# A change to a kernel

A Trainium2 kernel in raw Bass. Each change is traced through the code before it is run; then its result is given, and at the end why.

## The inputs

From the reference program:

~~~python
D_MODEL = 2048
BATCH = 1
SEQ = 256
DEPTH = 1
CTX_LEN = 256
GRID_W = 64
MIX_WIDTH = D_MODEL
MLSTM_HEAD_DIM = 128
MLSTM_HEADS = (MIX_WIDTH // 2) // MLSTM_HEAD_DIM
MLSTM_WIDTH = MLSTM_HEADS * MLSTM_HEAD_DIM
MLSTM_CHUNK = 128
DIFF_V_DIM = 128
DIFF_QK_DIM = DIFF_V_DIM // 2
DIFF_HEADS = (MIX_WIDTH - MLSTM_WIDTH) // DIFF_V_DIM
DIFF_WIDTH = DIFF_HEADS * DIFF_V_DIM
ROPE_FREQS = DIFF_QK_DIM // 4
ROPE_BASE = 10000.0
Q_BLOCK = 128
D_FF = 5632
CONV_W = 3
N_MOD = 6
EPS = 1e-6
OFF_MQ = 0
OFF_MK = MLSTM_WIDTH
OFF_MV = 2 * MLSTM_WIDTH
OFF_MO = 3 * MLSTM_WIDTH
OFF_MG = 4 * MLSTM_WIDTH
OFF_DQ = OFF_MG + 4 * MLSTM_HEADS
OFF_DK = OFF_DQ + DIFF_HEADS * 2 * DIFF_QK_DIM
OFF_DV = OFF_DK + DIFF_HEADS * 2 * DIFF_QK_DIM
IN_COLS = OFF_DV + DIFF_WIDTH
DEPTH_2 = 2
ROPE_THETA = 10000.0
GQA_HEADS = 8
GQA_KV_HEADS = 2
GQA_GROUP = GQA_HEADS // GQA_KV_HEADS
GQA_HEAD_DIM = 128
GQA_WIDTH = GQA_HEADS * GQA_HEAD_DIM
MLA_HEADS = 8
MLA_NOPE_DIM = 128
MLA_ROPE_DIM = 64
def setup_inputs(seed=0):
    out = dict(first_inputs(seed))
    for name, value in second_inputs(seed + 1).items():
        if name != "x":
            out[name + "_2"] = value
    return out
def setup_inputs(seed=0):
    import zlib
    import numpy as np
    out = dict(_drawn_inputs(seed))
    spreads = {}
    factors = {'g_pre_mix': 4.003,
     'g_post_mix': 3.4,
     'conv_qk_b': 8.0,
     'g_mlstm': 6.493,
     'lambda_q1': 8.0,
     'lambda_k1': 2.952,
     'lambda_q2': 2.944,
     'g_diff': 4.935,
     'g_pre_ffn': 2.818,
     'g_post_ffn': 3.78,
     'conv_ffn_b': 7.447,
     'ctx_2': 4.299,
     'b_ada_2': 8.0,
     'norm_g_2': 8.0,
     'q_gain_2': 8.0,
     'k_gain_2': 8.0,
     'cq_gain_2': 8.0,
     'ckv_gain_2': 8.0,
     'w_uq_2': 3.735,
     'final_g_2': 2.911}
    for name, (base, spread) in spreads.items():
        noise = np.random.default_rng([zlib.crc32(name.encode()), seed]).standard_normal(out[name].shape)
        drawn = base * np.exp(spread * noise) if base else spread * noise
        out[name] = __import__('jax').numpy.asarray(drawn.astype(out[name].dtype))
    for name, factor in factors.items():
        out[name] = (out[name] * factor).astype(out[name].dtype)
    return out
~~~

## The kernel

This version passes the check below. Parts that the changes do not touch are left out, as marked.

~~~python
import math
from contextlib import ExitStack
import numpy as np
import concourse.bass as bass
from concourse import mybir
F32 = mybir.dt.float32
F32R = mybir.dt.float32r
I32 = mybir.dt.int32
ACT = mybir.ActivationFunctionType
ALU = mybir.AluOpType
AX_X = mybir.AxisListType.X
P = 128
D = 2048
KT = D // P
LAT_TILES = (0, 1)
ALL_TILES = (0, 1, 2, 3)
CTX_TILES = (2, 3)
TOK = 4 * P
HEADS = 8
# ... lines 20 to 28 left out
RAW_SLOTS = 7
SPLIT_SLOTS = 4
MOD_COLS = 3
MOD_ROWS = 32 * MOD_COLS + 1
# ... lines 33 to 37 left out
TURN_AFTER = 2
LEAD = 4
LAM_INIT = 0.8 - 0.6 * math.exp(-0.0)
C_IDENT, C_TRIU, C_TRIL = 0, 128, 256
# ... lines 42 to 67 left out
        for at, n in ((C_GROPE, 32), (C_MROPE, 16)):
# ... lines 69 to 76 left out
class Group:
    def __init__(self, kind, w, ktiles, col, width, tiles, lhs, act, dve, pe=None, pool=None, store=None):
        self.kind, self.w, self.ktiles, self.col, self.width = kind, w, ktiles, col, width
        self.tiles, self.lhs = tiles, lhs
        self.act, self.dve, self.pe, self.pool, self.store = act, dve, pe, pool, store
        self.n_units = ktiles if kind == "F" else (ktiles + UNIT_K - 1) // UNIT_K
        self.units = []
        self.slots = []
        self.fmas = []
        self.both, self.fma, self.prefill = 0, None, None
        self.w_row, self.turn_rows, self.copy_rows = None, None, None
        self.turn_at = 0
        self.late = False
        self.rows = None
        self.fill_at = 0
        self.init_at = 0
        self.bank = 0
        self.number = None
        self.leave_after = LEAVE_AFTER
        self.leave_units = None
# ... lines 97 to 102 stand in the diff
        self.plains = {}
        self.banks_from = None
        self.sums_from = None
def leave_step(steps, at, g):
# ... lines 107 to 110 left out
class Phase:
    def __init__(self, steps, side, first, then, hooks):
        self.steps = steps
        self.hooks = hooks
# ... lines 115 to 118 left out
        self.early = 0
        self.ready = None
# ... lines 121 to 130 left out
        for at, (g, j) in enumerate(steps):
            if j == g.n_units - 1:
                turn = g.turn_at if g.kind == "F" else min(at + TURN_AFTER, end)
                leave = min(turn + SUM_LEAVE_AFTER, end) if g.kind == "F" else leave_step(steps, at, g)
# ... lines 135 to 141 stand in the diff
                    self.row_leaves.setdefault(leave, []).append(g)
                if g.store is not None:
                    self.stores.setdefault(min(leave + 1, end), []).append(g)
                if g.prefill is not None:
                    self.prefills.setdefault(g.fill_at, []).append(g)
            if j == 0 and g.pool is not None:
                self.inits.setdefault(g.init_at if g.kind == "F" else at, []).append(g)
def build(nc, A):
    ctx = ExitStack()
    with ctx:
        def sem(name):
            return ctx.enter_context(nc.semaphore(name))
        BASE = 16512
        KB = 1024
        S0 = BASE
        R0 = S0 + 14144
        H0 = R0 + 64 * KB
        W0 = H0 + 64 * KB
        SPARE = W0 + 64 * KB
        def place(name, shape, at, dt=F32):
            return nc.alloc_sbuf_tensor_at(name, shape, dt, offset=at)
        bank = ctx.enter_context(nc.psum_tensor("bank", [P, 8 * 512], F32))
        banks = [bank[:, 512 * i:512 * i + 512] for i in range(8)]
        at = [S0]
        def small(name, cols, dt=F32, rows=P):
# ... lines 167 to 170 left out
        vecT = small("vecT", 608)
# ... lines 172 to 176 left out
        tiny = small("tiny", 128)
# ... lines 178 to 180 left out
        ident = cst[:, C_IDENT:C_IDENT + P]
# ... lines 182 to 186 left out
        modv = mod[:, :].rearrange("p (v k c) -> p v k c", v=12, k=KT)
# ... lines 188 to 193 left out
        unit_used = sem("unit_used")
        plain_used = sem("plain_used")
        evac_act = sem("evac_act")
        evac_dve = sem("evac_dve")
# ... lines 198 to 205 left out
        sum_evac = sem("sum_evac")
# ... lines 207 to 221 left out
        second_squared = sem("second_squared")
        norm_res = sem("norm_res")
        res_out = sem("res_out")
        fin_out = sem("fin_out")
# ... lines 226 to 232 stand in the diff
        pool_order = sem("pool_order")
        lat_rs = sem("lat_rs")
        lat_tr = sem("lat_tr")
        lat_hi = sem("lat_hi")
# ... lines 237 to 245 left out
        norm_scale = sem("norm_scale")
# ... lines 247 to 291 left out
        def chain(eng, who, ins):
            counts[who] += 1
            ins.then_inc(order[who], 1)
            eng.wait_ge(order[who], counts[who])
# ... lines 296 to 299 left out
        program = []
        stage_count = [0]
        def stage(early=None, ready=None, fill=0, joined=False, **engines):
            stage_count[0] += 1
            program.append(("stage", (early, ready, fill, joined), engines))
        counted = {"main": 0, "slot": 0, "unit": 0, "fma": 0, "sum": 0, "group": 0, "mod": 0, "plain": 0, "rows": 0}
# ... lines 306 to 405 left out
        def rsqrt(dve, ms, y, t, scale):
            rsqrt_start(dve, ms, y, t, scale)
            rsqrt_steps(dve, ms, y, t, 2)
        def head_norms(dve, parts, stats, scratch, after=None):
# ... lines 410 to 490 left out
        V_GMIX, V_GFFN, V_NORM = 64, 80, (96, 112)
# ... lines 492 to 533 left out
        stage(early={"act": s0_act_loads}, pool=s0_pool, pe=s0_pe, act=s0_act, dve=s0_dve)
        neg_lam = lam[:, 5:6]
        tc = {"pe": 5, "act": 3, "dve": 6, "pool": 0}
        def step(who, n=1):
# ... lines 538 to 547 left out
                    def pool(e, i=i, col=col):
                        if i >= 2:
                            e.wait_ge(mod_out, i - 1)
                        e.dma_start(mrow[i % 2][32 * MOD_COLS:MOD_ROWS, :], b[:, col:col + 512]).then_inc(bias_landed[i % 2], 16)
                    def act(e, g, i=i):
                        if i >= 2:
                            e.wait_ge(mod_out, i - 1)
                        e.activation(mrow[i % 2][0:32 * MOD_COLS, :], banks[g.bank][0:32 * MOD_COLS, :], ACT.Copy).then_inc(row_ready, 1)
# ... lines 556 to 578 left out
        def sum_groups(w, b, pair, blk, vec=None, both=0, row=None, gain=None):
# ... lines 580 to 695 left out
            def pool(e):
                e.wait_ge(rows_stored, 16 * need)
                for i in range(n):
                    e.dma_start(dst[:, i, :], gate_rows[row + i:row + i + 1, :].broadcast_to([P, D])).then_inc(gate_landed, 16)
            return pool
        fill = {}
        n_seen = {"k": KT, "sq": 1, "res": 0}
        def join_hooks(steps, parts):
            hooks = {"pe": {}, "act": {}, "dve": {}, "pool": {}}
            for who, at, what in parts(lambda g, j: steps.index((g, j))):
                hooks[who].setdefault(at, []).append(what)
            return hooks
        def norm_join(group0, X, nt, z, tmp, hi, lo, gain, v_shift, v_scale, pre, late, spin):
            kb = n_seen["k"]
            n_seen["k"] += KT
            b0 = 4 - 4 * (counted["main"] % 2)
# ... lines 712 to 714 left out
            def scale_dve(q):
# ... lines 716 to 722 left out
            def late_scale(e):
                late.dve(e, late)
                e.wait_ge(sum_evac, late.number + 1)
                sc = modv[:, v_scale]
                g = vecT[:, gain:gain + KT].unsqueeze(2).broadcast_to([P, KT, 2])
                e.scalar_tensor_tensor(sc, sc, 1.0, g, ALU.add, ALU.mult).then_inc(norm_scale, 1)
# ... lines 729 to 738 left out
            def turn_pe(q):
# ... lines 740 to 748 left out
            scales = n_seen["scale"] = n_seen.get("scale", 0) + 1
            def affine_act(q):
                def act(e):
                    e.wait_ge(norm_scale, scales)
                    for k in (2 * q, 2 * q + 1):
# ... lines 754 to 756 left out
                        for a, b, c in segs:
                            last = e.activation(tmp[:, k % 4, a:b], banks[b0 + k % 4][:, a:b], ACT.Identity,
                                                bias=modv[:, v_shift, k, c:c + 1], scale=modv[:, v_scale, k, c:c + 1])
# ... lines 760 to 762 left out
                def pool(e):
                    k = 2 * q + 1
                    e.wait_ge(norm_aff, kb + k + 1)
                    e.tensor_copy(hi[:, k, 0:w], tmp[:, k % 4, 0:w]).then_inc(norm_hi, 1)
                return pool
            def split_dve(q):
                def dve(e):
                    for k in (2 * q, 2 * q + 1):
                        if k % 2:
                            e.wait_ge(norm_hi, (kb + k + 1) // 2)
                        else:
                            e.wait_ge(norm_aff, kb + k + 1)
                            chain(e, "dve", e.tensor_copy(hi[:, k, 0:w], tmp[:, k % 4, 0:w]))
                        e.tensor_tensor(lo[:, k, 0:w], tmp[:, k % 4, 0:w], hi[:, k, 0:w].bitcast(F32),
                                        ALU.subtract).then_inc(norm_split, 1)
                return dve
            def hooks(steps):
                def parts(at):
# ... lines 781 to 784 left out
                    for q in range(KT // 2):
# ... lines 786 to 788 left out
                        yield "pool", later, cast_pool(q)
                        yield "dve", later, split_dve(q)
                        if q + 2 < KT // 2:
                            yield "dve", later, scale_dve(q + 2)
                return join_hooks(steps, parts)
# ... lines 794 to 799 stand in the diff
            def pe(e, bank):
                e.wait_ge(lat_lo, n - 1)
                for t in range(len(tiles)):
                    mm = e.transpose(bank[:, P * t:P * t + P], X[:, t, P * k:P * k + P], ident)
                mm.then_inc(lat_tr, 1)
            def act(e, bank):
                e.wait_ge(lat_tr, n)
                e.activation(hi[:, k, 0:w], bank[:, 0:w], ACT.Copy, scale=vecT[:, scale + k:scale + k + 1]).then_inc(lat_hi, 1)
            def dve(e, bank):
                e.wait_ge(lat_hi, n)
                e.scalar_tensor_tensor(lo[:, k, 0:w], bank[:, 0:w], vecT[:, scale + k:scale + k + 1],
                                       hi[:, k, 0:w].bitcast(F32), ALU.mult, ALU.subtract).then_inc(lat_lo, 1)
            return pe, act, dve
        def rows_piece(X, hi, lo):
            n = n_seen["lat"] = n_seen.get("lat", 0) + 1
            def pe(e, bank):
                e.wait_ge(lat_lo, n - 1)
                for t in range(4):
                    mm = e.transpose(bank[:, P * t:P * t + P], X[:, t, :], ident)
                mm.then_inc(lat_tr, 1)
            def act(e, bank):
                e.wait_ge(lat_tr, n)
                e.activation(hi[:, :], bank[:, :], ACT.Copy).then_inc(lat_hi, 1)
            def dve(e, bank):
                e.wait_ge(lat_hi, n)
                e.tensor_tensor(lo[:, :], bank[:, :], hi[:, :].bitcast(F32), ALU.subtract).then_inc(lat_lo, 1)
            return pe, act, dve
        def turn_join(group0, X, tiles, hi, lo, order, held=0, more=None):
            base = n_seen.setdefault("cat", 0)
            n_seen["cat"] += KT
            nt = len(tiles)
            b0 = 4 - 4 * (counted["main"] % 2)
            w = P * nt
            def turn_pe(q):
# ... lines 834 to 845 left out
                def act(e):
                    for i in (2 * q, 2 * q + 1):
                        e.wait_ge(cat_tr, base + i + 1)
                        e.activation(hi[:, 2 * order[q] + i % 2, 0:w], banks[b0 + i % 4][:, 0:w], ACT.Copy).then_inc(cat_hi_done, 1)
# ... lines 850 to 858 left out
            def hooks(steps):
                def parts(at):
# ... lines 861 to 868 left out
            def ready(e, k):
                e.wait_ge(cat_lo_done, base + k + 1)
            def turned(e):
# ... lines 872 to 874 left out
            def act(e, g):
                for j, t in enumerate(g.tiles):
                    if j % 2 == 0:
                        last = e.activation(dst(t), banks[g.bank + j][:, 0:g.width], func)
                last.then_inc(evac_act, 1)
            return act
        def dve_copies(dst):
            def dve(e, g):
                for j, t in enumerate(g.tiles):
                    if j % 2 == 1:
                        last = e.tensor_copy(dst(t), banks[g.bank + j][:, 0:g.width])
                last.then_inc(evac_dve, 1)
# ... lines 887 to 890 left out
            def act(e, g):
                for j, t in enumerate(g.tiles):
                    last = e.activation(dst(t), banks[g.bank + j][:, 0:g.width], ACT.Copy)
                last.then_inc(evac_act, 1)
            def dve(e, g):
                e.sem_inc(evac_dve, 1)
            return Group("A", w, ktiles, col, width, tiles, lhs, act, dve)
        a_items, a_heads, a_kheads = [0], [0], [0]
        def attention(nheads, qtiles, key_tiles, comps, scale, q_of, k_of, v_of, out_of, bufs, group=1, pool=None, extra={}, ahead=0, probs_free=None):
# ... lines 900 to 1063 left out
            def pe(e, h):
                if h > 0:
                    e.wait_ge(a_qcopy, hb + h)
                for n in range(nq):
                    mm = e.transpose(q_bank[:, P * n:P * n + P], qr_of(h, n), ident)
                mm.then_inc(a_prep, 1)
# ... lines 1070 to 1136 left out
        def layer_attention(entry, qtiles, keys_of, queries, v_of, out_of, bufs, gates, gate_col, gates_out, extra={}, ahead=0, probs_free=None):
# ... lines 1138 to 1287 left out
        sums_l1 = [sum_groups(w_ada[1], b_ada[1:2, :], 1, blk, vec=9 + blk, both=1) for blk in range(2)]
# ... lines 1289 to 1295 left out
        QK = KT // 4
# ... lines 1297 to 1307 left out
            def dve(e):
                e.tensor_scalar(x1[:, t, :], x1[:, t, :], tiny[:, 56 + t:57 + t], None, ALU.mult).then_inc(norm_x, 1)
# ... lines 1310 to 1322 left out
            def act(e):
                e.wait_ge(norm_tr, k + 1)
                e.activation(xT[:, k, :], banks[2 + k % XB][:, :], ACT.Copy).then_inc(norm_copy[0], 1)
            return act
        def start_copy_dve(k):
            def dve(e):
                e.wait_ge(norm_tr, k + 1)
                e.tensor_copy(xT[:, k, :], banks[2 + k % XB][:, :]).then_inc(norm_copy[1], 1)
            return dve
        def start_scales(q):
            def dve(e):
                sc = modv[:, 1, QK * q:QK * q + QK, :]
                g = vecT[:, V_GMIX + QK * q:V_GMIX + QK * q + QK].unsqueeze(2).broadcast_to([P, QK, 2])
                e.wait_ge(mod_evac_dve, 2 * q + 2)
                e.scalar_tensor_tensor(sc, sc, 1.0, g, ALU.add, ALU.mult).then_inc(norm_mod, 1)
# ... lines 1338 to 1351 left out
            def pool(e):
                e.wait_ge(norm_aff, k + 1)
                e.tensor_copy(hT_hi[:, k, :], tmp1[:, k % 4, :]).then_inc(norm_hi, 1)
# ... lines 1355 to 1366 left out
            def pe(e):
                e.wait_ge(norm_split, k + 2)
# ... lines 1369 to 1377 left out
        gs = []
# ... lines 1379 to 1412 left out
        units = [unit for m in mods for unit in whole(m)]
# ... lines 1414 to 1424 left out
        hooks = {"pe": {}, "act": {}, "dve": {}, "pool": {}}
# ... lines 1426 to 1431 left out
        for at, k0, k1 in ((9, 0, 6), (12, 6, 12), (15, 12, 16)):
# ... lines 1433 to 1458 left out
        at = len(start) + 8
# ... lines 1460 to 1465 left out
        dq0.bank, dk0.bank = 2, 4
# ... lines 1467 to 1513 left out
            def act(e, g):
                ap(e, g)
                e.wait_ge(conv_in, 4 * n + 4)
                e.sem_inc(evac_act, 1)
# ... lines 1518 to 1544 left out
            def act(e, g):
                for j in (0, 2):
                    last = e.activation(mv[:, j, 4 * q:4 * q + 4, 0:HD],
                                        banks[g.bank + j][:, :].rearrange("p (h d) -> p h d", d=HD), ACT.Copy)
                last.then_inc(evac_act, 1)
            def dve(e, g):
                for j in (1, 3):
                    last = e.tensor_copy(mv[:, j, 4 * q:4 * q + 4, 0:HD],
                                         banks[g.bank + j][:, :].rearrange("p (h d) -> p h d", d=HD))
                last.then_inc(evac_dve, 1)
            return Group("A", w_in, KT, 2048 + 512 * q, 512, ALL_TILES, lhs1, act, dve)
        def act_only(dst, func):
            def act(e, g):
                for j, t in enumerate(g.tiles):
                    last = e.activation(dst(t), banks[g.bank + j][:, 0:g.width], func)
                last.then_inc(evac_act, 1)
            def dve(e, g):
                e.wait_ge(unit_used, g.units[-1] + 1)
                e.sem_inc(evac_dve, 1)
# ... lines 1564 to 1655 left out
            def dve(e):
                e.tensor_tensor(f[:, :, sh:P], a_[:, :, sh:P], a_[:, :, 0:P - sh], ALU.max)
                e.tensor_copy(f[:, :, 0:sh], a_[:, :, 0:sh])
                e.tensor_tensor(b[:, :, 0:P - sh], b_[:, :, 0:P - sh], b_[:, :, sh:P], ALU.max)
                chain(e, "dve", e.tensor_copy(b[:, :, P - sh:P], b_[:, :, P - sh:P]))
# ... lines 1661 to 1725 left out
            def pe(e):
                e.wait_ge(t_dve, g_dve + n)
# ... lines 1728 to 1942 left out
        stage(fill=SPLIT_SLOTS, pe=m_pe, act=m_act, pool=m_pool, dve=m_dve)
# ... lines 1944 to 1957 left out
            def pool(e):
                aux_dmas(e, [(X[:, 0:2, :], x_src.rearrange("(t p) d -> p t d", p=P))])
                gate_load(gate, row, 1, stored)(e)
# ... lines 1961 to 1980 left out
        def residual(last_group, u, X, out, junk, need, ctx_done=None):
# ... lines 1982 to 2010 left out
            def pool(e):
                e.wait_ge(norm_res, rb + 4)
                aux_dmas(e, [(x_spill.rearrange("(t p) d -> p t d", p=P), out[:, 0:2, :])])
# ... lines 2014 to 2050 left out
            def act(e, g):
                e.activation(out[:, 0, :], banks[g.bank][:, :], ACT.Copy).then_inc(evac_act, 1)
            def dve(e, g):
                e.tensor_copy(out[:, 1, :], banks[g.bank + 1][:, :]).then_inc(evac_dve, 1)
# ... lines 2055 to 2110 left out
        gs = []
# ... lines 2112 to 2132 left out
        def res2(e):
            e.wait_ge(prods, FF_TILES // 4)
            e.wait_ge(unit_used, gs_up[-1].units[-1] + 1)
# ... lines 2136 to 2138 left out
        def ctx_load(e):
            e.wait_ge(unit_used, gs_down[3].units[ctx_free - 1] + 1)
            e.dma_start(X3[:, 2:4, :], A["ctx_2"][0].rearrange("(t p) d -> p t d", p=P)).then_inc(ctx2_landed, 16)
        def ctx_squares(t):
            def act(e):
                e.wait_ge(ctx2_landed, 16)
                b = gs_down[3].bank
                for i in range(4):
                    chain(e, "act", e.activation(banks[b + 2 + i % 2][:, :], X3[:, 2 + t, 512 * i:512 * i + 512], ACT.Square,
                                                 accum_out=tiny[:, 12 + 4 * t + i:13 + 4 * t + i]))
                e.sem_inc(ctx_sq, 1)
# ... lines 2150 to 2153 left out
        def down_hooks(steps):
            def parts(at):
                yield "pool", at(gs_down[3], ctx_free), ctx_load
                yield "act", at(gs_down[3], ctx_free + 7), ctx_squares(0)
                yield "act", at(gs_down[3], ctx_free + 9), ctx_squares(1)
            return join_hooks(steps, parts)
        sums_l0[1][1].late = True
        gemms(gs_down, sums_l0[1], lead=12, tail=12, first=res2, hooks=down_hooks, ready=ready_prods, prev=gs_up[-2:], fill=3)
# ... lines 2162 to 2167 stand in the diff
            qt = LAT_TILES if last else ALL_TILES
            nq = len(qt)
            hi = place(tag + "_hT_hi", [P, KT, TOK], RA, F32R)
            lo = place(tag + "_hT_lo", [P, KT, TOK], RA + 32 * KB, F32R)
            tmp = place(tag + "_tmp", [P, 4, TOK], RB + 40 * KB)
# ... lines 2173 to 2189 left out
            def squares(e, g, stat, parts):
                n = len(g.tiles)
                for j in list(range(0, n, 2)) + list(range(1, n, 2)):
                    if j == 1:
                        e.wait_ge(evac_dve, g.number + 1)
# ... lines 2195 to 2218 left out
            gs = [Group("A", w, KT, 1024, 512, ALL_TILES, lhs, kv_act, kv_dve)]
# ... lines 2220 to 2226 left out
            for i, (c, dcol) in enumerate(((1536, 0), (2048, 512), (3648, 1024), (4160, 1536))):
                n = n_gst[0]
                n_gst[0] += 1
                def g_act(e, g, i=i, n=n):
# ... lines 2231 to 2234 left out
                    x_.then_inc(evac_act, 1)
                def g_dve(e, g):
                    e.wait_ge(unit_used, g.units[-1] + 1)
                    e.sem_inc(evac_dve, 1)
                def g_pool(e, g, n=n, dcol=dcol):
                    e.wait_ge(evac_act, g.number + 1)
# ... lines 2241 to 2251 left out
            def pre_pool(e):
                aux_dmas(e, [(qg[:, :], A["q_gain_2"][l:l + 1, :].broadcast_to([P, HD])),
                             (kg[:, :], A["k_gain_2"][l:l + 1, :].broadcast_to([P, HD]))])
            q_group, kr_group = gs[2], gs[5]
# ... lines 2256 to 2263 stand in the diff
                e.wait_ge(evac_act, q_group.number + 1)
                e.wait_ge(aux_landed, need)
                rsqrt_start(e, ms_h, y_h, t_h, 1.0 / HD)
            def heads_rsqrt_rest(e):
                rsqrt_steps(e, ms_h, y_h, t_h, 2)
            def heads_scale(heads, gain):
                def dve(e):
                    for x, y in heads:
                        last = e.scalar_tensor_tensor(x, x, y, gain, ALU.mult, ALU.mult)
                    chain(e, "dve", last)
# ... lines 2274 to 2277 left out
            def kr_rope(e):
                e.wait_ge(evac_act, kr_group.number + 1)
# ... lines 2280 to 2283 left out
            def lat_rsqrt(e):
                e.wait_ge(evac_act, kr_group.number + 1)
                chain(e, "dve", e.tensor_tensor(ms_l[:, nq:nl], ms_l[:, nq:nl], ckv_rest, ALU.add))
                rsqrt_start(e, ms_l, y_l, t_l, 1.0 / 512)
            def lat_rsqrt_rest(e):
                rsqrt_steps(e, ms_l, y_l, t_l, 2)
                e.sem_inc(lat_rs, 1)
# ... lines 2291 to 2300 left out
            def in_hooks(steps):
# ... lines 2302 to 2314 left out
                hook(hooks, "dve", main_units(steps, 3 + (2 * n if last else n), q_group), lambda e: e.sem_inc(heads_done, 1))
# ... lines 2316 to 2319 left out
                    hook(hooks, "act", main_units(steps, 3 + i // 2, kr_group), lat_scale(i, i + 2))
                hook(hooks, "act", len(steps), lat_done)
                return hooks
            n_gst_now = n_gst[0]
            def gates_stored(e):
# ... lines 2325 to 2331 stand in the diff
            pieces += [turn_piece(ckv, ALL_TILES, k_, ckT_hi, ckT_lo, V_CKV[l]) for k_ in range(4)]
            pieces.append(rows_piece(ckv_kr[:, :, 512:640], kr_hi, kr_lo))
            FIRST = 6 if last else 0
            keys_of = lambda t: ALL_TILES if t in LAT_TILES else CTX_TILES
            gates = place(tag + "_gates", [P, 2, nq, HD], R0 + 4 * KB * (RAW_SLOTS + 2 * SPLIT_SLOTS))
# ... lines 2337 to 2346 left out
            def first_head_pe(e):
                e.wait_ge(heads_done, n_heads)
                e.wait_ge(evac_act, in_before.number + 1)
                e.wait_ge(evac_dve, in_before.number + 1)
# ... lines 2351 to 2354 left out
            def first_head_dve(e):
                e.wait_ge(unit_used, in_last.units[-1] + 1)
# ... lines 2357 to 2377 left out
                def act(e, g):
                    for j in range(4):
                        last = e.activation(qn[:, h0 + j, :], banks[g.bank + j][:, 0:P * nq], ACT.Copy, scale=mla_scale)
                    last.then_inc(evac_act, 1)
                def dve(e, g):
                    e.sem_inc(evac_dve, 1)
# ... lines 2384 to 2395 left out
                def dve(e, g):
                    e.sem_inc(evac_dve, 1)
# ... lines 2398 to 2421 left out
            gs = [q_nope(0), q_nope(4), q_rope(), k_nope(0), k_nope(4), v_part(0, proj), v_part(4, proj)]
# ... lines 2423 to 2427 left out
            def qr_hooks(steps):
                hooks = {"pe": {}, "act": {}, "dve": {}, "pool": {}}
                parts = []
# ... lines 2431 to 2466 left out
            gate = place(tag + "_gate", [P, 1 if last else 2, D], RA + 32 * KB)
            n_gate = 1 if last else 2
            load_gate = gate_load(gate, 4 if last else 2, n_gate, rows_l1 if last else rows_l0)
            Xr = place(tag + "_Xr", [P, nq, D], RA)
            yt = place(tag + "_yt", [P, 512], RA + 48 * KB)
# ... lines 2472 to 2481 left out
            rj = place(tag + "_rj", [P, 512], RA + 52 * KB)
            zf = place("fin_z", [P, 2, D], RA + 16 * KB) if last else None
            FIN = 1280
            n_res = n_seen.setdefault("out", 0)
            n_seen["out"] += 4 * nq
            def res_act(i):
                def act(e, g):
                    for j, t in enumerate(g.tiles):
                        e.wait_ge(res_out, n_res + nq * i + j + 1)
                        chain(e, "act", e.activation(rj[:, :], Xr[:, t, 512 * i:512 * i + 512], ACT.Square,
                                                     accum_out=tiny[:, 4 * t + i:4 * t + i + 1]))
                    e.sem_inc(evac_act, 1)
                return act
            def res_dve(i):
                def dve(e, g):
# ... lines 2497 to 2500 left out
                    for j, t in enumerate(g.tiles):
                        chain(e, "dve", e.tensor_tensor(yt[:, :], banks[g.bank + j][:, :], gate[:, t // 2, c], ALU.mult))
                        e.tensor_tensor(Xr[:, t, c], Xr[:, t, c], yt[:, :], ALU.add).then_inc(res_out, 1)
                        e.wait_ge(res_out, n_res + nq * i + j + 1)
                    e.sem_inc(evac_dve, 1)
                return dve
            def last_act(e, g):
                for t in LAT_TILES:
                    e.wait_ge(res_out, n_res + 7 + t)
                    e.activation(rj[:, :], Xr[:, t, 1536:2048], ACT.Square, accum_out=tiny[:, 4 * t + 3:4 * t + 4]).then_inc(fin_sq, 1)
                    e.wait_ge(fin_out, t + 1)
                    c = slice(0 if t == 0 else FIN, 2048)
                    e.activation(zf[:, t, c], zf[:, t, c], ACT.Copy, scale=tiny[:, 56 + t:57 + t]).then_inc(fin_act_out, 1)
            def last_dve(e, g):
# ... lines 2515 to 2521 stand in the diff
                    e.tensor_tensor(Xr[:, t, c], Xr[:, t, c], yt[:, :], ALU.add).then_inc(res_out, 1)
                    e.wait_ge(res_out, n_res + 7 + t)
                    chain(e, "dve", e.tensor_tensor(zf[:, t, c], Xr[:, t, c], fg_[:, c], ALU.mult))
                    e.wait_ge(fin_sq, t + 1)
# ... lines 2526 to 2528 left out
                    e.sem_inc(fin_out, 1)
                e.tensor_scalar(zf[:, 1, 0:FIN], zf[:, 1, 0:FIN], tiny[:, 57:58], None, ALU.mult).then_inc(fin_dve_out, 1)
            def final(i):
                def dve(e):
                    c = slice(512 * i, 512 * i + 512)
                    for t in LAT_TILES:
                        x_ = e.tensor_tensor(zf[:, t, c], Xr[:, t, c], fg_[:, c], ALU.mult)
                    chain(e, "dve", x_)
                return dve
# ... lines 2538 to 2556 stand in the diff
                aux_total(1)
# ... lines 2558 to 2564 stand in the diff
                    hook(hooks, "dve", main_units(steps, 2, gs[i]), final(i))
                return hooks
            gemms(gs, [], lead=6, hooks=fin_hooks, ready=ready_cat)
            return zf, FIN
        n_gst = [0]
        fg_ = place("fin_g", [P, D], H0 + 40 * KB)
        Xr, pre3, prev3 = layer(0, H0, W0, X3, pre2, gs_down[2:4], sums_l0[1][1])
# ... lines 2572 to 2578 left out
        def split_and_leave(e, who, phase, split, leave, side=None):
# ... lines 2580 to 2601 left out
        def barrier(e, who, n, wait=True):
# ... lines 2603 to 2608 left out
        def walk(e, who, do_gemms, split=None):
            n_bar = 0
            pending = False
            for at, (kind, how, what) in enumerate(program):
# ... lines 2613 to 2615 left out
                else:
                    early, ready, ahead, joined = how
# ... lines 2618 to 2637 left out
        def _(sp):
            for phase in [what for kind, _, what in program if kind == "gemms"]:
                for g, j in phase.steps:
# ... lines 2641 to 2645 left out
                    if s >= RAW_SLOTS:
                        freed, count = slot_free[s - RAW_SLOTS]
# ... lines 2648 to 2694 left out
        def dve_split(e, g, j):
# ... lines 2696 to 2743 left out
        def pe_unit(e, g, j, ready=None, tiles=None):
# ... lines 2745 to 2749 left out
            hi, lo = slot(w_hi[u % SPLIT_SLOTS], g.width), slot(w_lo[u % SPLIT_SLOTS], g.width)
            for kk in range(UNIT_K):
# ... lines 2752 to 2765 left out
                else:
                    xh, xl = g.lhs
                    n = P * len(g.tiles)
                    for q in range((g.width + P - 1) // P):
                        m = min(P, g.width)
                        o = banks[g.bank + q][0:m, 0:n]
                        c = slice(P * q, P * q + m)
# ... lines 2773 to 2786 stand in the diff
                if (g, j) in phase.needs:
                    phase.needs[g, j](e)
                if j == 0 and g.sums_from is not None:
                    e.wait_ge(sum_evac, g.sums_from.number + 1)
                if j == 0 and g.banks_from is not None:
                    before = g.banks_from
                    if before.kind == "M":
                        e.wait_ge(row_ready, before.number + 1)
                        if g.kind != "M":
                            e.wait_ge(mod_evac_dve, before.number + 1)
                    else:
                        e.wait_ge(evac_act, before.number + 1)
                        e.wait_ge(evac_dve, before.number + 1)
# ... lines 2800 to 2805 stand in the diff
                hooks = phase.hooks.get("pe", {})
                held = []
                for at, (g, j) in enumerate(phase.steps + [(None, 0)]):
                    for m in phase.turns.get(at, []):
# ... lines 2810 to 2849 left out
~~~

## The check

Each version is built for the chip and then run in the instruction-level simulator with its race detector on. The run must end, and the outputs must be finite and agree with the reference within bounds. A version can fail by a data race, a semaphore race, a deadlock, NaN or inf, wrong values, a read of memory that it has not written, or a refusal by the build. The simulator fills memory that was never written with NaN and refuses most reads of bytes that still belong to an earlier tile.

## Change 1, to the kernel above

~~~diff
--- before.py
+++ after.py
@@ -97,6 +97,13 @@
         self.later = []
         self.order = list(range(self.n_units))
         self.tail = 0
+        self.head = 0
+        self.sets = ()
+        self.tail_pieces = {}
+        self.head_pieces = {}
+        self.head_ready = None
+        self.set_base = 0
+        self.turn_in_tail = False
         self.pick = None
         self.landed = []
         self.plain = set()
@@ -135,7 +142,7 @@
                 for who in () if g.late else ("act", "dve"):
                     at_ = at + {"act": 2, "dve": 4}[who] if g.kind == "M" else min(leave + 1, end) if g.rows is not None else leave
                     self.leaves[who].setdefault(at_, []).append(g)
-                if g.pe is not None:
+                if g.pe is not None and not g.turn_in_tail:
                     self.turns.setdefault(turn, []).append(g)
                 if g.rows is not None:
                     self.row_turns.setdefault(min(turn + 1, end), []).append(g)
@@ -226,7 +233,14 @@
         out_landed = sem("out_landed")
         fin_dve_out = sem("fin_dve_out")
         fin_act_out = sem("fin_act_out")
-        first_tile_out = sem("first_tile_out")
+        set_out = sem("set_out")
+        set_rows = {"dve": sem("set_rows_dve"), "act": sem("set_rows_act")}
+        set_tr = sem("set_tr")
+        set_aff = sem("set_aff")
+        set_hi = sem("set_hi")
+        set_split = sem("set_split")
+        set_sq = sem("set_sq")
+        set_rs = sem("set_rs")
         fin_sq = sem("fin_sq")
         act_order = sem("act_order")
         dve_order = sem("dve_order")
@@ -794,6 +808,99 @@
             def ready(e, k):
                 e.wait_ge(norm_split, kb + k + 1)
             return hooks, ready
+        def norm_sets(group0, X, sets, nt, bufs, ring, tmp, hi, lo, gain, v_shift, v_scale, late, bank_at, head=4):
+            n = n_seen.setdefault("set", {"k": 0, "dve": 0, "act": 0})
+            scales = n_seen["scale"] = n_seen.get("scale", 0) + 1
+            kb = n["k"]
+            b0 = 4 - 4 * (counted["main"] % 2)
+            items = [(q, s) for s in range(len(sets)) for q in range(head)] + [(q, None) for q in range(head, KT // 2)]
+            n["k"] += 2 * len(items)
+            spots, zs, makers = [], [], []
+            for i, (q, s) in enumerate(items):
+                if s is None:
+                    spots.append([b0 + (2 * (q % 2) + 2 + kk) % 4 for kk in range(2)])
+                    zs.append(ring[q % 2])
+                else:
+                    spots.append(bank_at[s][q % len(bank_at[s])])
+                    zs.append(bufs[i % len(bufs)])
+                who = "act" if s is not None and q >= 2 else "dve"
+                n[who] += 1
+                makers.append((who, n[who]))
+            def tiles_of(i):
+                s = items[i][1]
+                return sets[s] if s is not None else tuple(range(nt))
+            def cols(i):
+                t = tiles_of(i)
+                return slice(P * t[0], P * t[-1] + P)
+            def z_made(e, i):
+                q = items[i][0]
+                who, count = makers[i]
+                users = [m for m in range(i) if zs[m] is zs[i]]
+                if users:
+                    e.wait_ge(set_tr, kb + 2 * users[-1] + 2)
+                for n_, t in enumerate(tiles_of(i)):
+                    rows = X[:, t, 2 * P * q:2 * P * q + 2 * P]
+                    if who == "dve":
+                        last = e.tensor_scalar(zs[i][:, n_, :], rows, tiny[:, 56 + t:57 + t], None, ALU.mult)
+                    else:
+                        last = e.activation(zs[i][:, n_, :], rows, ACT.Copy, scale=tiny[:, 56 + t:57 + t])
+                last.then_inc(set_rows[who], 1)
+            def turn_pe(i):
+                def pe(e):
+                    who, count = makers[i]
+                    e.wait_ge(set_rows[who], count)
+                    for kk in range(2):
+                        b = spots[i][kk]
+                        users = [2 * m + k2 for m in range(i) for k2 in range(2) if spots[m][k2] == b]
+                        if users:
+                            e.wait_ge(set_aff, kb + users[-1] + 1)
+                        for n_ in range(len(tiles_of(i))):
+                            mm = e.transpose(banks[b][:, P * n_:P * n_ + P], zs[i][:, n_, P * kk:P * kk + P], ident)
+                        mm.then_inc(set_tr, 1)
+                return pe
+            def affine(e, i):
+                q = items[i][0]
+                e.wait_ge(norm_scale, scales)
+                for kk in range(2):
+                    p, k = 2 * i + kk, 2 * q + kk
+                    b = spots[i][kk]
+                    e.wait_ge(set_tr, kb + p + 1)
+                    if p >= 4:
+                        e.wait_ge(set_split, kb + p - 3)
+                    tiles = tiles_of(i)
+                    for pair in range(2):
+                        mine = [t for t in tiles if t // 2 == pair]
+                        if mine:
+                            at = P * tiles.index(mine[0])
+                            last = e.activation(tmp[:, p % 4, P * mine[0]:P * mine[-1] + P], banks[b][:, at:at + P * len(mine)], ACT.Identity,
+                                                bias=modv[:, v_shift, k, pair:pair + 1], scale=modv[:, v_scale, k, pair:pair + 1])
+                    last.then_inc(set_aff, 1)
+            def cast(e, i):
+                p, k = 2 * i + 1, 2 * items[i][0] + 1
+                e.wait_ge(set_aff, kb + p + 1)
+                e.tensor_copy(hi[:, k, cols(i)], tmp[:, p % 4, cols(i)]).then_inc(set_hi, 1)
+            def split(e, i):
+                for kk in range(2):
+                    p, k = 2 * i + kk, 2 * items[i][0] + kk
+                    if kk:
+                        e.wait_ge(set_hi, kb // 2 + i + 1)
+                    else:
+                        e.wait_ge(set_aff, kb + p + 1)
+                        chain(e, "dve", e.tensor_copy(hi[:, k, cols(i)], tmp[:, p % 4, cols(i)]))
+                    e.tensor_tensor(lo[:, k, cols(i)], tmp[:, p % 4, cols(i)], hi[:, k, cols(i)].bitcast(F32),
+                                    ALU.subtract).then_inc(set_split, 1)
+            def late_scale(e):
+                late.dve(e, late)
+                e.wait_ge(sum_evac, late.number + 1)
+                sc = modv[:, v_scale]
+                g = vecT[:, gain:gain + KT].unsqueeze(2).broadcast_to([P, KT, 2])
+                e.scalar_tensor_tensor(sc, sc, 1.0, g, ALU.add, ALU.mult).then_inc(norm_scale, 1)
+            def ready(e, k, s=None):
+                i = items.index((k // 2, s if k < 2 * head else None))
+                e.wait_ge(set_split, kb + 2 * i + k % 2 + 1)
+            def turned_to(e, i):
+                e.wait_ge(set_tr, kb + 2 * i + 2)
+            return dict(z=z_made, turn=turn_pe, affine=affine, cast=cast, split=split, late_scale=late_scale, ready=ready, turned=turned_to)
         def turn_piece(X, tiles, k, hi, lo, scale):
             n = n_seen["lat"] = n_seen.get("lat", 0) + 1
             w = P * len(tiles)
@@ -2162,6 +2269,104 @@
         junk4 = place("l0_junk", [P, 1024], W0 + 32 * KB)
         pre2 = residual(gs_down[3], y2, X2, X3, junk4, need2, ctx_done)
         SQ, SK = 1024, 256
+        between = {}
+        def between_layers(group0, X, done, pre_pool, tmp, hi, lo, late):
+            out_group, gate, yt, junk, res = done["group"], done["gate"], done["yt"], done["junk"], done["base"]
+            sets = out_group.sets
+            b = out_group.bank
+            bufs = [place(f"l1_zs{i}", [P, 2, 2 * P], H0 + (56 + 2 * i) * KB) for i in range(3)]
+            ring = [place(f"l1_zr{i}", [P, 4, 2 * P], H0 + (48 + 4 * i) * KB) for i in range(2)]
+            N = norm_sets(group0, X, sets, 4, bufs, ring, tmp, hi, lo, V_NORM[1], 9, 10, late,
+                          [[(b + 2, b + 3)], [(b, b + 1), (b + 2, b + 3)]])
+            z, turn, affine, cast, split = (N[what] for what in ("z", "turn", "affine", "cast", "split"))
+            c = slice(1536, 2048)
+            def residual_dve(e, s):
+                for n, t in enumerate(sets[s]):
+                    chain(e, "dve", e.tensor_tensor(yt[:, :], banks[b + t][:, :], gate[:, t // 2, c], ALU.mult))
+                    e.tensor_tensor(X[:, t, c], X[:, t, c], yt[:, :], ALU.add).then_inc(res_out, 1)
+                    e.wait_ge(res_out, res + 2 * s + n + 1)
+            def squares_act(e, s):
+                for n, t in enumerate(sets[s]):
+                    e.wait_ge(res_out, res + 2 * s + n + 1)
+                    chain(e, "act", e.activation(junk[:, :], X[:, t, c], ACT.Square, accum_out=tiny[:, 4 * t + 3:4 * t + 4]))
+                e.sem_inc(set_sq, 1)
+            def scale_dve(e, s):
+                t0, n = sets[s][0], len(sets[s])
+                e.wait_ge(set_sq, s + 1)
+                chain(e, "dve", e.reduce_sum(tiny[:, 112 + t0:112 + t0 + n], tiny[:, 4 * t0:4 * t0 + 4 * n].rearrange("p (t i) -> p t i", i=4), AX_X))
+                rsqrt(e, tiny[:, 112 + t0:112 + t0 + n], tiny[:, 56 + t0:56 + t0 + n], tiny[:, 64 + t0:64 + t0 + n], 1.0 / D)
+                e.sem_inc(set_rs, 1)
+            def dve(e, g):
+                e.wait_ge(set_out, 1)
+                residual_dve(e, 0)
+                N["late_scale"](e)
+                scale_dve(e, 0)
+                z(e, 0)
+                dve_split(e, group0, 0)
+                z(e, 1)
+                split(e, 0)
+                dve_split(e, group0, 1)
+                split(e, 1)
+                dve_split(e, group0, 2)
+                e.wait_ge(unit_used, out_group.units[-1] + 1)
+                residual_dve(e, 1)
+                e.sem_inc(evac_dve, 1)
+                split(e, 2)
+                dve_split(e, group0, 3)
+                split(e, 3)
+                scale_dve(e, 1)
+                z(e, 4)
+                z(e, 5)
+                split(e, 4)
+                split(e, 5)
+            def act(e, g):
+                squares_act(e, 0)
+                act_split(e, group0, 0)
+                act_split(e, group0, 1)
+                e.wait_ge(set_rs, 1)
+                z(e, 2)
+                affine(e, 0)
+                z(e, 3)
+                act_split(e, group0, 2)
+                affine(e, 1)
+                act_split(e, group0, 3)
+                affine(e, 2)
+                squares_act(e, 1)
+                e.sem_inc(evac_act, 1)
+                affine(e, 3)
+                e.wait_ge(set_rs, 2)
+                affine(e, 4)
+                z(e, 6)
+                affine(e, 5)
+                z(e, 7)
+            def pool(e):
+                for i in range(4):
+                    cast(e, i)
+                done["spill"](e)
+                cast(e, 4)
+                cast(e, 5)
+            between["act"], between["dve"] = act, dve
+            out_group.tail_pieces[1, 7] = [turn(0)]
+            group0.head, group0.sets, group0.head_ready = 4, sets, N["ready"]
+            group0.head_pieces.update({(0, 0): [turn(1)], (0, 1): [turn(2)], (0, 2): [turn(3)], (1, 0): [turn(4), turn(5)],
+                                       (1, 1): [turn(6)], (1, 2): [turn(7)], (1, 3): [turn(8)]})
+            def gains_pool(e):
+                N["turned"](e, 7)
+                pre_pool(e)
+            def hooks(steps):
+                def parts(at):
+                    yield "pool", 0, pool
+                    for n in range(6):
+                        if n < 3:
+                            yield "pe", at(group0, 4 + n), turn(9 + n)
+                        yield "act", at(group0, 4 + n) if n < 4 else at(group0, 7) + n - 3, lambda e, n=n: affine(e, 6 + n)
+                        yield "pool", at(group0, 4 + n) if n < 4 else at(group0, 7) + n - 3, lambda e, n=n: cast(e, 6 + n)
+                        if n < 4:
+                            yield "dve", at(group0, 4 + n), lambda e, n=n: z(e, 8 + n)
+                        yield "dve", at(group0, 4 + n) if n < 4 else at(group0, 7) + n - 3, lambda e, n=n: split(e, 6 + n)
+                    yield "pool", at(group0, 7) + 2, gains_pool
+                return join_hooks(steps, parts)
+            return hooks, N["ready"]
         def layer(l, RA, RB, X, pre_norm, prev, late):
             last = l == 1
             tag = f"l{l}"
@@ -2256,8 +2461,11 @@
             def norm_pool(e):
                 pre_norm["pool"](e)
                 pre_pool(e)
-            join, ready_norm = norm_join(gs[0], X, 4, z, tmp, hi, lo, V_NORM[l], 6 + 3 * l, 7 + 3 * l,
-                                         dict(pre_norm, pool=norm_pool), late, 4 if last else 7)
+            if last:
+                join, ready_norm = between_layers(gs[0], X, pre_norm, pre_pool, tmp, hi, lo, late)
+            else:
+                join, ready_norm = norm_join(gs[0], X, 4, z, tmp, hi, lo, V_NORM[l], 6 + 3 * l, 7 + 3 * l,
+                                             dict(pre_norm, pool=norm_pool), late, 7)
             rs_now = n_seen["rs"] = n_seen.get("rs", 0) + 1
             scaled_now = n_seen["scaled"] = n_seen.get("scaled", 0) + nl
             def heads_rsqrt(e):
@@ -2325,7 +2533,9 @@
                 e.wait_ge(g_stored[0], 16 * (n_gst_now // 2))
             gemms(gs, sums_g0 + sums_l1[0] if not last else sums_g1, then=gates_stored,
                   hosts=None if last else [(5, 15), (24, 19), (45, 14), (63, 12)],
-                  hooks=in_hooks, ready=ready_norm, prev=prev, fill=3, late=late)
+                  hooks=in_hooks, ready=ready_norm, prev=prev, fill=0 if last else 3, late=late)
+            if last:
+                program[-1][2].early = gs[0].head
             kr_hi = place(tag + "_kr_hi", [P, TOK], RB + 60 * KB, F32R)
             kr_lo = place(tag + "_kr_lo", [P, TOK], RB + 62 * KB, F32R)
             pieces = [turn_piece(cq, qt, k_, cqT_hi, cqT_lo, V_CQ[l]) for k_ in range(4)]
@@ -2515,7 +2725,7 @@
                 c = slice(1536, 2048)
                 for t in LAT_TILES:
                     if t == 0:
-                        e.wait_ge(first_tile_out, 1)
+                        e.wait_ge(set_out, g.set_base + 1)
                     else:
                         e.wait_ge(unit_used, g.units[-1] + 1)
                     chain(e, "dve", e.tensor_tensor(yt[:, :], banks[g.bank + t][:, :], gate[:, 0, c], ALU.mult))
@@ -2538,19 +2748,18 @@
             gs = [Group("A", A["w_out_2"][l], KT, 512 * i, 512, qt, (c_hi, c_lo), last_act if last and i == 3 else res_act(i),
                         last_dve if last and i == 3 else res_dve(i)) for i in range(4)]
             if last:
-                gs[3].tail = SPLIT_SLOTS
-            out_group = gs[3]
+                gs[3].tail, gs[3].sets, gs[3].set_base = SPLIT_SLOTS, ((0,), (1,)), 1
+            else:
+                gs[3].tail, gs[3].sets = SPLIT_SLOTS, (CTX_TILES, LAT_TILES)
+                gs[3].act = lambda e, g: between["act"](e, g)
+                gs[3].dve = lambda e, g: between["dve"](e, g)
             def loads_at(at):
                 yield "pool", at(gs[0], 7) + 1, res_pool
             join, ready_cat, turned = turn_join(gs[0], o, qt, c_hi, c_lo, list(range(8)), more=loads_at)
-            def sums_in(e, meanwhile=None):
-                if meanwhile is not None:
-                    meanwhile(e)
-                e.wait_ge(evac_act, out_group.number + 1)
-                chain(e, "dve", e.reduce_sum(tiny[:, 112:112 + nq], tiny[:, 0:4 * nq].rearrange("p (t i) -> p t i", i=4), AX_X))
-                rsqrt(e, tiny[:, 112:112 + nq], tiny[:, 56:56 + nq], tiny[:, 64:64 + nq], 1.0 / D)
             if not last:
                 sums_l1[1][1].late = True
+                sums_l1[1][1].turn_in_tail = True
+                gs[3].tail_pieces[1, 4] = [lambda e: sums_l1[1][1].pe(e, sums_l1[1][1])]
                 for g in gs[0:3]:
                     g.leave_units = 3
                 gemms(gs, sums_l1[1], hosts=[(2, 12), (18, 13)], hooks=join, ready=ready_cat)
@@ -2558,7 +2767,8 @@
                 def spill(e):
                     e.wait_ge(res_out, n_res + 4 * nq)
                     aux_dmas(e, [(x_spill.rearrange("(t p) d -> p t d", p=P), Xr[:, 0:2, :])])
-                return Xr, dict(act=lambda e: None, dve=sums_in, pool=spill), gs[2:4]
+                out = dict(group=gs[3], gate=gate, yt=yt, junk=rj, base=n_res + 3 * nq, spill=spill)
+                return Xr, out, gs[2:4]
             def fin_hooks(steps):
                 hooks = join(steps)
                 for i in range(3):
@@ -2773,14 +2983,22 @@
                         e.matmul(o, hi[:, kk, c], xh[:, k, 0:n], start=first, stop=False)
                         e.matmul(o, hi[:, kk, c], xl[:, k, 0:n], start=False, stop=False)
                         mm = e.matmul(o, lo[:, kk, c], xh[:, k, 0:n], start=False, stop=last)
-            if tiles is None or g.tiles[-1] in tiles:
+            if tiles is None or tiles == g.sets[-1]:
                 mm.then_inc(unit_used, 1)
             elif j == g.n_units - 1:
-                mm.then_inc(first_tile_out, 1)
+                mm.then_inc(set_out, 1)
         def pe_tail(e, g):
-            for t in g.tiles:
+            for s, tiles in enumerate(g.sets):
                 for j in range(g.n_units - g.tail, g.n_units):
-                    pe_unit(e, g, j, tiles=(t,))
+                    for piece in g.tail_pieces.get((s, j), ()):
+                        piece(e)
+                    pe_unit(e, g, j, tiles=tiles)
+        def pe_head(e, g):
+            for s, tiles in enumerate(g.sets):
+                for j in range(g.head):
+                    for piece in g.head_pieces.get((s, j), ()):
+                        piece(e)
+                    pe_unit(e, g, j, lambda e, k, s=s: g.head_ready(e, k, s), tiles)
         @block.tensor
         def _(pe):
             def run(e, phase, g, j):
@@ -2800,6 +3018,10 @@
                 if g.tail and j >= g.n_units - g.tail:
                     if j == g.n_units - 1:
                         pe_tail(e, g)
+                    return
+                if j < g.head:
+                    if j == g.head - 1:
+                        pe_head(e, g)
                     return
                 pe_unit(e, g, j, phase.ready if g is phase.steps[0][0] else None)
             def do(e, phase):
~~~

### Trace

1. Hunks in order.
 - `Group` gains `head`, `sets`, `tail_pieces`, `head_pieces`, `set_base`, `turn_in_tail`.
 - `Phase` drops the PE turn of a group with `turn_in_tail`.
 - `first_tile_out` becomes `set_out`, and eight other `set_*` semaphores appear.
 - `norm_sets` adds a norm by token sets, with buffers `bufs`, `ring` and `tmp`.
 - `between_layers` joins layer 0's last output group to layer 1's first group.
 - Layer 1 uses it, with `fill=0` and `early = 4`.
 - `last_dve` waits on `g.set_base + 1`.
 - Layer 0's `gs[3]` gets sets (2,3) and (0,1); the late sum's turn moves into the tail.
 - `sums_in` goes, and the returned dictionary changes.
 - `pe_unit`, `pe_tail`, `pe_head` and `run` work by set.

2. `set_out` counts. `elif j == g.n_units - 1: mm.then_inc(set_out, 1)` fires once in layer 0 (CTX unit 7) and once in layer 1 (tile 0). The waits are 1 and `set_base + 1` = 2. Head passes reach only j=3, so their first set increments neither semaphore, and `unit_used` rises once per unit, on `g.sets[-1]`. Counts agree.

3. Item numbering. Set 0 holds items 0..3, set 1 items 4..7, full-width q=4..7 items 8..11. DVE makes 0,1,4,5,8..11 and ACT makes 2,3,6,7, each in its own program order, so `set_rows` counts 1,2,3... match. PE turns run 0; 1,2,3; 4,5; 6; 7; 8; 9,10,11, so `set_tr` reaches 2i+2 after item i. Affine, cast and split each run 0..11. With one call, `kb` = 0.

4. Does a z buffer get overwritten early? `bufs[i % 3]`: item 3 follows 0 and waits `set_tr` 2; item 4 follows 1 and waits 4; item 5 waits 6; item 6 waits 8; item 7 waits 10. Ring item 10 waits 18 and item 11 waits 20. `tmp[:, p % 4]` at p=4 waits `set_split` 1, at p=23 waits 20. Each wait names the last reader.

5. Banks. CTX results lie in b+2,b+3 and LAT in b,b+1. Turn 0 writes b+2,b+3 while LAT uses the other pair; its z(0) follows `residual_dve(e, 0)` through `set_rows`, so the old contents have been read. Turn 1 waits `set_aff` 1 and 2. Turn 4 writes b,b+1 only after z(4), which follows `residual_dve(e, 1)`. Turn 8 (b+2,b+3) waits `set_aff` 15 and 16. Turn 10 waits 17 and 18; turn 11 on b,b+1 waits 19 and 20. The Trainium skill's PSUM page makes two engines on one bank and quadrant an error; these waits are per bank, so no pair overlaps.

6. Can the tail deadlock on the four split slots? `dve_split(group0, 0)` needs out unit 4 freed by the LAT pass. Before that unit PE runs the late sum's turn, and DVE's `late_scale` consumes it. PE does LAT units 4,5,6, then turn 0 waits for z(0), which DVE emits before any group0 split. Its inputs are CTX sums: `set_sq` 1 comes from ACT before its first split. ACT splits 0 and 1 need units 4 and 5, already passed. Affine 0 then goes, split 0 follows, and PE finishes unit 7. No cycle there.

7. Head, set 0. Turn 1 needs z(1), done before `split(e, 0)`. ACT affine 1 needs turn 1; ACT split 3 needs out unit 7; affine 2 needs turn 2 and `set_split` 1,2. Turn 3 needs z(3) and `set_aff` 5,6. DVE's `residual_dve(e, 1)` waits only for out unit 7. ACT's second squares wait for that residual, which waits for nothing of ACT beyond affine 1. Closed.

8. Head, set 1. z(4) waits `set_tr` 4 and z(5) waits 6. ACT affine 4, z(6), affine 5, z(7) match turns 4 and 5 at (1,0). Turn 7 precedes unit (1,2), which needs split 6 from the hook at group0 unit 4. Splitting unit 4 needs only (1,0) finished, and unit 5 only (1,1). Turn 8 needs z(8) at that same hook and affine 7 one step later. Unit 7's split needs (1,3), whose inputs come from hooks at units 4 and 5. The main stream advances.

9. Later hooks. PE at unit 5 waits for z(10), emitted by DVE at unit 6, whose slot was freed by (1,2). Turn 11 at unit 6 needs z(11) and affine 9, both at unit 7. Affine 10 and 11 follow at +1 and +2. An evacuation of group0 placed before +2 would stall; `leave_step` is left out, so nothing printed shows that.

10. SBUF overlap. Given the call `layer(0, H0, W0, ...)`, layer 0's gate is at H0+32..48 KiB, yt at 48..50, rj at 52..54. If layer 1 swaps the regions, tmp occupies H0+40..48, on top of `gate[:, 1]`. Is that still read? Row 1 serves CTX tiles, consumed in set 0; ACT's first affine waits `set_rs` 1, after them. LAT reads row 0 at 32..40, clear of tmp. Ring 0 covers yt, last used in residual 1, before DVE's z(8), with chained waits. zs occupy H0+56..62; no printed layer 0 tensor still in use is there. The gain load waits `turned(7)`, the last reader of zs.

11. Do layer 1's hi and lo overwrite the concatenated input that tail units read? Its placement is left out. Assuming the same 32 KiB layout in the other region, split 0 writes chunks 0 and 1 only. Turn 0 sits after LAT unit 6, and the Trainium skill's TensorE page says matmuls complete in program order, so only chunks 14 and 15 remain to be read. Split 1 needs turn 1, which follows unit 7. This placement fits the order exactly.

12. Residual and statistics. `base = n_res + 12`; set 0 waits 13,14 and set 1 waits 15,16, matching `spill`'s 16. Squares fill `tiny[4t+3]`, and the reduce takes 4·t0 to 4·t0+4·n: columns 8..15, then 0..7. Scale columns 58,59 then 56,57 match `56 + t`. The modulation pair is `t // 2`, CTX = 1, and shift 9, scale 10 equal 6+3, 7+3.

13. Pool: casts 0..3, spill issue, casts 4,5. Spill needs residual 1, which does not need cast 4, so no cycle. The tensor_copy operands are in SBUF, legal for that engine. `early = 4` skips exactly the four units split in the tail, provided the first four steps are main units; the scheduler is left out.

14. Weighing. No printed line yields a certain fault. The riskiest new access is the write of hi/lo chunks 0,1 and of tmp over the old gate while layer 0's tail still runs; turn 0's place before (1,7) and the wait on `set_rs` 1 close both. Remaining risk lies in hidden placements and leave steps. A pass is forecast.

Verdict before the run: it passes the check (chance of passing: 75 in 100).

### Result

The version passed the check. It also gave the right result on a Trainium2 chip.

## Why change 1 passed

A near version failed with a data race:

~~~text
PsumBankConflict: PSUM bank conflict (core 0): Activation READ(bank) and the earlier PE WRITE(bank) both use PSUM bank 6, partitions 0-31, and nothing orders them: the earlier instruction is PE instruction #10911 and engine Activation is only synchronized with PE instructions through #10909.
Prior Instruction I-26818 :  PE Matmult out=[dt.float32@bank_set+3456:[[4096, 128], [1, 128]]] in=[dt.float32@cst_49_set:[[1156, 128], [1, 128]], dt.float32@l1_zs0_215_set+384:[[512, 128], [1, 128]]] start_tensor_calc=True stop_tensor_calc=True is_transpose=True tile_size=(128, 128) tile_position=(0, 0)  update:S[set_tr]++1
[cut]
~~~

From that version to this one (the hunks that bear on the fault; one other is left out):

~~~diff
--- before.py
+++ after.py
@@ -819,9 +819,8 @@
             for i, (q, s) in enumerate(items):
                 if s is None:
-                    spots.append([(b0 + (2 * (q % 2) + 2 + kk) % 4, 0) for kk in range(2)])
+                    spots.append([b0 + (2 * (q % 2) + 2 + kk) % 4 for kk in range(2)])
                     zs.append(ring[q % 2])
                 else:
-                    b = bank_at[s][q % len(bank_at[s])]
-                    spots.append([(b, P * len(sets[s]) * kk) for kk in range(2)])
+                    spots.append(bank_at[s][q % len(bank_at[s])])
                     zs.append(bufs[i % len(bufs)])
                 who = "act" if s is not None and q >= 2 else "dve"
@@ -853,10 +851,10 @@
                     e.wait_ge(set_rows[who], count)
                     for kk in range(2):
-                        b, c = spots[i][kk]
-                        users = [2 * m + k2 for m in range(i) for k2 in range(2) if spots[m][k2][0] == b]
+                        b = spots[i][kk]
+                        users = [2 * m + k2 for m in range(i) for k2 in range(2) if spots[m][k2] == b]
                         if users:
                             e.wait_ge(set_aff, kb + users[-1] + 1)
                         for n_ in range(len(tiles_of(i))):
-                            mm = e.transpose(banks[b][:, c + P * n_:c + P * n_ + P], zs[i][:, n_, P * kk:P * kk + P], ident)
+                            mm = e.transpose(banks[b][:, P * n_:P * n_ + P], zs[i][:, n_, P * kk:P * kk + P], ident)
                         mm.then_inc(set_tr, 1)
                 return pe
@@ -866,5 +864,5 @@
                 for kk in range(2):
                     p, k = 2 * i + kk, 2 * q + kk
-                    b, c = spots[i][kk]
+                    b = spots[i][kk]
                     e.wait_ge(set_tr, kb + p + 1)
                     if p >= 4:
@@ -874,5 +872,5 @@
                         mine = [t for t in tiles if t // 2 == pair]
                         if mine:
-                            at = c + P * tiles.index(mine[0])
+                            at = P * tiles.index(mine[0])
                             last = e.activation(tmp[:, p % 4, P * mine[0]:P * mine[-1] + P], banks[b][:, at:at + P * len(mine)], ACT.Identity,
                                                 bias=modv[:, v_shift, k, pair:pair + 1], scale=modv[:, v_scale, k, pair:pair + 1])
@@ -2280,5 +2278,5 @@
             ring = [place(f"l1_zr{i}", [P, 4, 2 * P], H0 + (48 + 4 * i) * KB) for i in range(2)]
             N = norm_sets(group0, X, sets, 4, bufs, ring, tmp, hi, lo, V_NORM[1], 9, 10, late,
-                          [(b + 2, b + 3), (b, b + 1)])
+                          [[(b + 2, b + 3)], [(b, b + 1), (b + 2, b + 3)]])
             z, turn, affine, cast, split = (N[what] for what in ("z", "turn", "affine", "cast", "split"))
             c = slice(1536, 2048)
~~~

The easiest place to break is the PSUM bank of the two transposes inside one item. `turn_pe` counts `set_tr` after each `kk`, and `affine` reads `kk` = 0 after only `e.wait_ge(set_tr, kb + p + 1)`. PE may then already be writing `kk` = 1.

The near version put both halves in one bank, split only by column (`P * len(sets[s]) * kk`). The message fits this. Output offset 3456 is 6·512 + 384, so bank 6, column 384. The input `l1_zs0` + 384 is `n_` = 1, `kk` = 1. Activation is ordered only through #10909, and the write is #10911. The item is likely item 0, if `b` is 4.

Here the bank is `b = spots[i][kk]`, and the list `[[(b + 2, b + 3)], [(b, b + 1), (b + 2, b + 3)]]` gives the halves different banks. Reuse waits for the last reader of that bank: turn 1 needs `set_aff` 1 and then 2, turn 5 needs 7 and 8. Each read waits for its own transpose.

The deciding rule is that two engines may not touch one bank and quadrant at once, even at disjoint columns. The PSUM page states it and the message enforces it. The chip also gave the right result.

The trace in hindsight. The forecast was right. Step 5 decided it, by following banks and `set_aff` counts. It never tested the read of `kk` = 0 beside the write of `kk` = 1 in the same item, which is where the near version failed. The distinct banks it listed do close that case. 

Recounted against the code, the `set_tr` waits 2, 4, 6, 8, 10, 18 and 20, the `set_aff` pairs 15/16, 17/18 and 19/20, and `set_split` 1 and 20 all hold.

Steps 9, 10, 11 and 13 leaned on left-out lines: leave steps, layer 1's call, the concatenated input's placement, and the scheduler. The result settles those doubts for this build. Step 14 ranked the `hi`/`lo` and `tmp` overlays above the bank pairing that actually failed nearby.

To carry over. When transposes are pipelined with another engine's read and counted one by one, check that the piece being read and the next piece being written lie in different PSUM banks. Disjoint columns of one bank do not separate them; then check that each bank's reuse waits for its last reader.
